# A change to a kernel

A Trainium2 kernel in raw Bass. Each change is traced through the code before it is run; then its result is given, and at the end why.

## The inputs

From the reference program:

~~~python
D_MODEL = 2048
BATCH = 1
SEQ = 256
DEPTH = 2
HEAD_DIM = 128
N_HEADS = D_MODEL // HEAD_DIM
A_Q_HEADS = N_HEADS // 2
A_KV_HEADS = A_Q_HEADS // 4
A_HALF_WINDOW = 128
B_HEADS = N_HEADS - A_Q_HEADS
B_CONFIGS = ((128, 1), (512, 4), (2048, 16))
C_HEADS = N_HEADS
GRID_W = 64
NA_KH = 8
NA_KW = 16
RMS_EPS = 1e-5
NEG = -1e30
A_Q_COLS = A_Q_HEADS * HEAD_DIM
A_KV_COLS = A_KV_HEADS * HEAD_DIM
B_COLS = B_HEADS * HEAD_DIM
AB_WIDTH = A_Q_COLS + B_COLS
AB_SPLITS = (A_Q_COLS,
             A_Q_COLS + A_KV_COLS,
             A_Q_COLS + 2 * A_KV_COLS,
             A_Q_COLS + 2 * A_KV_COLS + B_COLS,
             A_Q_COLS + 2 * A_KV_COLS + 2 * B_COLS,
             A_Q_COLS + 2 * A_KV_COLS + 3 * B_COLS)
AB_IN_COLS = A_Q_COLS + 2 * A_KV_COLS + 3 * B_COLS + AB_WIDTH
C_WIDTH = C_HEADS * HEAD_DIM
C_IN_COLS = 4 * C_WIDTH
DEPTH_2 = 1
POOL_WINDOWS = (2, 4, 8, 16)
POOL_GROUPS = 4
POOL_GROUP_DIM = D_MODEL // 16
GDN_HEAD_DIM = 128
GDN_CONV = 4
def setup_inputs(seed=0):
    out = dict(first_inputs(seed))
    for name, value in second_inputs(seed + 1).items():
        if name != "x":
            out[name + "_2"] = value
    return out
def setup_inputs(seed=0):
    import zlib
    import numpy as np
    out = dict(_drawn_inputs(seed))
    spreads = {}
    factors = {'ln_ab': 7.675,
     'sink_a': 4.877,
     'ln_c': 8.0,
     'rpb_c': 4.262,
     'norm1_w_2': 3.823,
     'pool_b_2': 64.0,
     'gdn_norm_w_2': 23.605,
     'lru_conv_b_2': 10.573,
     'lru_ba_2': 200.0,
     'lru_bx_2': 198.16,
     'norm2_w_2': 12.386,
     'final_norm_w_2': 22.687,
     'pool_scale_2': 7.782}
    for name, (base, spread) in spreads.items():
        noise = np.random.default_rng([zlib.crc32(name.encode()), seed]).standard_normal(out[name].shape)
        drawn = base * np.exp(spread * noise) if base else spread * noise
        out[name] = __import__('jax').numpy.asarray(drawn.astype(out[name].dtype))
    for name, factor in factors.items():
        out[name] = (out[name] * factor).astype(out[name].dtype)
    return out
~~~

## The kernel

This version passes the check below. Parts that the changes do not touch are left out, as marked.

~~~python
from contextlib import ExitStack
import concourse.bass as bass
from concourse import mybir
F32, FR = mybir.dt.float32, mybir.dt.float32r
ALU, ACT, AX_X = mybir.AluOpType, mybir.ActivationFunctionType, mybir.AxisListType.X
P = 128
S = 256
D = 2048
NT = S // P
NK = D // P
PANEL = 512
QK = 4
HEADS = 16
# ... lines 14 to 22 stand in the diff
FFN_GROUPS = 3
N_AB, N_OUT, N_C, N_IN2, N_FFN = 13, 4, 16, 10, 12
AT_AB = 0
AT_OUT_AB = AT_AB + N_AB
AT_C = AT_OUT_AB + N_OUT
AT_OUT_C = AT_C + N_C
# ... lines 29 to 40 left out
AB_BY_TOKEN, C_BY_TOKEN = (5, 8), (2, 5, 8, 11)
LOW_C = N_AB - len(AB_BY_TOKEN)
# ... lines 43 to 48 left out
PR_LN_AB, PR_LN_C, PR_N1, PR_N2 = 0, 16, 32, 48
PR_LRU_CONV, PR_LRU_CB, PR_BA, PR_BX, PR_LAM, PR_PB, PR_PS, PR_GN = 64, 88, 94, 100, 106, 112, 116, 120
PR1 = 121
PR_GDN_CONV = PR1
PR_FFN_CONV = PR1 + 72
PR_END = PR_FFN_CONV + 144
# ... lines 55 to 58 left out
        self.eng, self.sem, self.n = eng, sem, 0
# ... lines 60 to 64 left out
    def link(self, ins):
        self.then(ins)
        self.wait()
def program(nc, a):
    ctx = ExitStack()
    with ctx:
        def sb(name, shape, dt=F32):
            return ctx.enter_context(nc.sbuf_tensor(name, shape, dt))
        def sem(name):
            return ctx.enter_context(nc.semaphore(name))
        resid = sb("resid", [P, NT, D])
        act_x = sb("act_x", [P, NK, 2, S], FR)
        act_hi, act_lo = act_x[:, :, 0, :], act_x[:, :, 1, :]
# ... lines 78 to 80 left out
        work = sb("work", [P, 28, S])
        ident = sb("ident", [P, P])
        params = sb("params", [P, -(-PR_END // 16) * 16])
        sinks = sb("sinks", [P, HEADS])
        small = sb("small", [P, 256])
        gates = sb("gates", [P, 176])
        ones = sb("ones", [P, P])
        token_scale = sb("token_scale", [P, S])
        scale_diag = sb("scale_diag", [P, NT, P])
        squared = sb("squared", [P, NT, PANEL])
        sb("apart", [P, APART])
        with nc.sbuf_tensor("proj", [P, 64, S], F32) as proj:
# ... lines 93 to 95 left out
        ff_hi, ff_lo = ff_x[:, :, 0, :], ff_x[:, :, 1, :]
        acc = ctx.enter_context(nc.psum_tensor("acc", [P, 2, 2 * PANEL], F32))
        aux = ctx.enter_context(nc.psum_tensor("aux", [P, 4, PANEL], F32))
# ... lines 99 to 104 stand in the diff
        low_copied, summed, evacuated = sem("low_copied"), sem("summed"), sem("evacuated")
# ... lines 106 to 108 left out
        scale_diag_ready, scale_mm, scale_out = sem("scale_diag_ready"), sem("scale_mm"), sem("scale_out")
        turned, hi_act, lo_act = sem("turned"), sem("hi_act"), sem("lo_act")
        ones_ready = sem("ones_ready")
        params_turned, params_ready = sem("params_turned"), sem("params_ready")
        z_ready = sem("z_ready")
        v_turned, v_ready = sem("v_turned"), sem("v_ready")
        scores_ready, biased, neg_max, probs_exp = sem("scores_ready"), sem("biased"), sem("neg_max"), sem("probs_exp")
        probs_ready, probs_turned, probs_out = sem("probs_ready"), sem("probs_turned"), sem("probs_out")
        o_ready, o_out, gated, y_hi, y_lo = (sem(n) for n in ("o_ready", "o_out", "gated", "y_hi", "y_lo"))
        bias_landed = [sem(f"bias_landed{b}") for b in range(2)]
        rpb_landed = [sem(f"rpb_landed{b}") for b in range(2)]
        rpb_spread, bias_masked, mask_landed = sem("rpb_spread"), sem("bias_masked"), sem("mask_landed")
# ... lines 121 to 123 left out
        half_done, last_added, last_gain, last_squares, last_var, last_std, last_rstd = (
            sem(n) for n in ("half_done", "last_added", "last_gain", "last_squares", "last_var", "last_std", "last_rstd"))
# ... lines 126 to 149 left out
        T = lambda b: work[:, 2 * b:2 * b + 2, :]
        E = lambda b: work[:, 4 + 2 * b:6 + 2 * b, :]
        PT = lambda b: work[:, 8 + 2 * b:10 + 2 * b, :]
        AB_K = lambda n: 16 + n // 4 if n < 8 else n + 12 if n < 12 else n + 16
        AB_V = lambda n: 18 + n // 4 if n < 8 else n + 16 if n < 12 else n + 20
        key_tile = lambda layer, n: n + 16 if layer else AB_K(n)
        value_tile = lambda layer, n: n + 32 if layer else AB_V(n)
        needs = lambda layer, n: AT_C + 3 * (n // 4) + 3 if layer else AB_NEEDS[n // 4]
# ... lines 158 to 163 stand in the diff
        ss_f, two_var, two_std, two_rstd = small[:, 20:22], small[:, 8:12], small[:, 12:16], small[:, 16:20]
        mx = lambda b: small[:, 8 + 8 * b:10 + 8 * b]
        nm = lambda b: small[:, 10 + 8 * b:12 + 8 * b]
# ... lines 167 to 169 left out
        rden = lambda b: small[:, 26 + 4 * b:28 + 4 * b]
        xt = proj[:, 48:64, :]
# ... lines 172 to 179 left out
        wide = lambda v: v.rearrange("p k n -> p (k n)").rearrange("p (k n) -> p k n", n=S)
# ... lines 181 to 187 stand in the diff
        blocks = lambda first, n: proj[:, first:first + n // 2, :].rearrange("p a (b s) -> p (a b) s", b=2)
# ... lines 189 to 191 left out
        lru_w = wblocks(6, 12)
# ... lines 193 to 198 stand in the diff
        inv_norm = lambda x: small[:, 8 + 8 * x:16 + 8 * x]
# ... lines 200 to 207 left out
        gB, gX, gXT = blocks(Q0, 12), blocks(K0, 12), blocks(V0, 12)
        gU = blocks(CONV0 + 12, 12)
        gBm, gW1 = blocks(CONV0, 12), blocks(GR0, 12)
# ... lines 211 to 231 left out
        def _(sp):
# ... lines 233 to 259 left out
            def load_small():
                for out, src in (
# ... lines 262 to 265 left out
                    sp.dma_start(out, src).then_inc(mid_landed, 16)
            def load_first(c):
                sp.dma_start(wide(raw[:, c]), up_piece(a["w_in_ab"], 0)(c)).then_inc(raw_landed[c], 16)
            def load_xt(i):
# ... lines 270 to 290 stand in the diff
                elif p > 0:
                    load_up(p, a["w_in_ab"], col)
                if p == 2:
                    sp.dma_start(cmask, a["cmask"]).then_inc(mask_landed, 16)
# ... lines 295 to 332 left out
        def _(act):
            chain = Chain(act, act_chain)
            copy = lambda out, in_, **k: nc.scalar.activation(out, in_, ACT.Copy, **k)
            def split(gp, c, first=False):
                act.wait_ge(raw_landed[c], 16 * gp + 16)
                if not first:
                    act.wait_ge(w_used, 4 * gp + c - 1)
                copy(w_hi[:, c % 2], raw[:, c]).then_inc(hi_ready, 1)
# ... lines 341 to 343 left out
            def panel(gp, out, between=None, late=False, flip=0):
                for c in range(4):
                    if c % 2 == 1 and not (late and c == 1):
                        low_to(gp, c // 2, out(c // 2), flip)
                    if c < 2:
                        split(gp, c + 2)
                    else:
                        split(gp + 1, c - 2)
                    if late and c == 1:
                        if gp == AT_IN2:
                            act.wait_ge(resid_normed, 1)
                        low_to(gp, 0, out(0), flip)
                    if between:
                        between(c)
# ... lines 358 to 395 left out
            def sum_into(k, gp0, gain=None, x_hi=None, also=None, last=False, begun=False):
                for i in range(N_OUT):
                    def between(c):
                        if c == 1 and i > 0:
                            summed_squares(k, gp0, i - 1)
                        if c == 2 and i > 0 and x_hi is not None:
                            high_of_x(k, i - 1, gain, x_hi)
                        if also:
                            also(i, c)
                    out_panel(gp0 + i, between, last=last and i == N_OUT - 1, begun=begun and i == 0)
                if x_hi is not None:
                    high_of_x(k, N_OUT - 1, gain, x_hi)
                summed_squares(k, gp0, N_OUT - 1)
                root(k)
            def high_of_x(k, i, gain, x_hi):
# ... lines 411 to 431 stand in the diff
            def exps(layer, n, b):
                n0 = HEADS * layer
                act.wait_ge(neg_max, n0 + n + 1)
# ... lines 435 to 441 stand in the diff
                ins.then_inc(probs_exp, 1)
                if not isinstance(n, int) or n + 2 < HEADS:
                    load_bias(layer, n + 2, b)
            def turn_out(layer, n, b):
                n0 = HEADS * layer
# ... lines 447 to 453 stand in the diff
                        b = c // 2
# ... lines 455 to 458 left out
            def silu(j):
                z = proj[:, Z_TILE + 4 * j:Z_TILE + 4 * j + 4, :]
# ... lines 461 to 467 stand in the diff
                        turn_out(layer, HEADS - 1, 1)
# ... lines 469 to 475 left out
                        high(layer, c - 1)
# ... lines 477 to 482 stand in the diff
                bank = aux[:, 0, 2 * P:2 * P + 24].rearrange("p (t n) -> p t n", t=NT)
                if (p, c) == (0, 0):
                    act.wait_ge(mid_landed, 16 * 8)
                    copy(gw_hi, gate_w).then_inc(gw_high, 1)
# ... lines 487 to 596 left out
            def ffn():
# ... lines 598 to 622 left out
                def last_panels(gp):
# ... lines 624 to 630 left out
                    for c in range(2, 4):
                        act.wait_ge(raw_landed[c], 16 * gp + 16)
                        act.wait_ge(w_used, 4 * gp + c - 3)
                        copy(w_hi[:, c - 2], raw[:, c]).then_inc(hi_ready, 1)
                    summed_squares(4, gp - (N_OUT - 1), N_OUT - 2)
                    for t in range(NT):
# ... lines 637 to 644 stand in the diff
# ... lines 645 to 648 left out
# ... lines 649 to 692 stand in the diff
            for r in range(2):
                for i, (tile, step, head) in enumerate(C_SIX):
                    p = 6 * r + 3 + i
                    hook = None if head is None else attend(1, 8 * r + head)
                    if p in C_BY_TOKEN:
                        out_panel(AT_C + p, hook)
# ... lines 699 to 705 stand in the diff
            sum_into(3, AT_OUT2, PR_N2, ff_hi, begun=True)
            act.dma_start(final_gain, row_of(a["final_norm_w_2"], D)).then_inc(final_landed, 16)
            ffn()
        @block.vector
        def _(dve):
# ... lines 711 to 714 left out
            def split(gp, c):
                dve.wait_ge(hi_ready, 4 * gp + c + 1)
                tt(w_lo[:, c % 2], raw[:, c], w_hi[:, c % 2].bitcast(F32), ALU.subtract).then_inc(lo_ready, 1)
            def panel(gp, out, between=None, before=None, late=False, unfinished=False):
                for c in range(3 if unfinished else 4):
                    if before:
                        before(c)
                    if c == (2 if late else 1):
                        dve.wait_ge(w_used, 4 * gp + 2)
                        out(0)
                    if c == 3:
                        dve.wait_ge(w_used, 4 * gp + 4)
                        out(1)
                    if c < 2:
                        split(gp, c + 2)
                    else:
                        split(gp + 1, c - 2)
                    if between:
                        between(c)
# ... lines 734 to 771 left out
            def diagonal(k, scale):
                if k > 0:
                    dve.wait_ge(scale_mm, k)
                tt(scale_diag[:], ident[:].unsqueeze(1).broadcast_to([P, NT, P]),
# ... lines 776 to 782 stand in the diff
                    if h == 0:
                        scale_row(k)
                    to_tile(tile, h, n)
                return out
# ... lines 787 to 796 left out
            def two_norms(k):
# ... lines 798 to 803 left out
                stt(two_var[:, 2:4], ss_f, 1.0 / D, var, ALU.mult, ALU.add).then_inc(var_ready, 1)
# ... lines 805 to 807 left out
            def low_of_x(k, i, gain, x_hi, x_lo):
# ... lines 809 to 817 stand in the diff
                    def between(c):
                        if c == 2 and i > 0:
# ... lines 820 to 830 stand in the diff
                if layer == 0:
                    dve.wait_ge(bias_landed[b], 16 * (n // 2 + 1))
                else:
# ... lines 834 to 843 stand in the diff
                    ins = ts(nm(b), mx(b), -1.0, None, ALU.mult)
                ins.then_inc(neg_max, 1)
            def normalise(layer, n, b):
                dve.wait_ge(probs_exp, HEADS * layer + n + 1)
                if layer == 0:
                    chain.link(tt(den(b), rs(b), es(b), ALU.add))
                    chain.link(nc.vector.reciprocal(rden(b), den(b)))
# ... lines 851 to 857 stand in the diff
                nc.vector.tensor_copy(proj[:, n, :], aux[:, 2, S:2 * S]).then_inc(o_out, 1)
            def attend(layer, n):
                def between(c):
# ... lines 861 to 867 stand in the diff
# ... lines 868 to 871 left out
            def gate(layer, j):
                dve.wait_ge(z_ready, 4 * layer + j + 1)
                if j == HEADS // 4 - 1:
                    dve.wait_ge(o_out, HEADS * (layer + 1))
                y = proj[:, 4 * j:4 * j + 4, :]
# ... lines 877 to 884 stand in the diff
                        out_out(layer, HEADS - 2)
                        dve.wait_ge(o_out, HEADS * layer + 12)
# ... lines 887 to 1126 left out
            def ffn():
# ... lines 1128 to 1200 left out
                down(FFN_GROUPS - 1, last=True)
# ... lines 1202 to 1223 stand in the diff
            for p in range(1, N_AB - 1):
# ... lines 1225 to 1228 left out
                else:
# ... lines 1230 to 1237 stand in the diff
                for i, (tile, step, head) in enumerate(C_SIX):
# ... lines 1239 to 1256 left out
            token_norm(3, 1e-6)
# ... lines 1258 to 1263 stand in the diff
                tt(resid[:, t, LAST], resid[:, t, LAST], acc[:, 1, t * PANEL:(t + 1) * PANEL], ALU.add
# ... lines 1265 to 1273 stand in the diff
                dve.wait_ge(last_gain, t + 1)
                for piece in PIECES:
                    ts(resid[:, t, piece], x_f[:, t, piece], rstd[:, one], None, ALU.mult).then_inc(out_ready, 1)
        @block.gpsimd
        def _(pool):
# ... lines 1279 to 1286 stand in the diff
                    mask(4 * j + i, i % 2)
# ... lines 1288 to 1302 left out
            for g, d in enumerate(sums):
# ... lines 1304 to 1312 stand in the diff
            first_level(0)
# ... lines 1314 to 1330 left out
        def _(pe):
# ... lines 1332 to 1350 left out
            def panel(gp, x, between=None, ready=None, within=None, amid=None, after_out=False, flip=0):
                for c in range(4):
                    h, r = c // 2, c % 2
                    if r == 0 and after_out:
                        pe.wait_ge(evacuated, 2 * gp - 2 + 2 * h)
                    elif r == 0 and gp > 0:
                        pe.wait_ge(evacuated, 2 * gp - 1 + h)
                    out = lambda j: acc[:, h ^ flip, j * PANEL:(j + 1) * PANEL]
                    pe.wait_ge(hi_ready, 4 * gp + c + 1)
                    for q in range(2):
                        if ready and h == 0:
                            ready(2 * r + q)
                        for j in range(2):
                            for k in range(4 * q, 4 * q + 4):
                                mm(out(j), wide(w_hi[:, c % 2])[:, k, j * P:(j + 1) * P],
                                   x[:, 8 * r + k, :, :].rearrange("p a s -> p (a s)"),
                                   start=(r == 0 and k == 0), stop=False, skip_group_check=True)
                        if within and q == 0:
                            within(c)
                    if amid:
                        amid(c)
                    pe.wait_ge(lo_ready, 4 * gp + c + 1)
                    for j in range(2):
                        for k in range(8):
                            ins = mm(out(j)[:, 0:S], wide(w_lo[:, c % 2])[:, k, j * P:(j + 1) * P],
                                     x[:, 8 * r + k, 0, :], start=False, stop=(r == 1 and k == 7),
                                     skip_group_check=True)
                    ins.then_inc(w_used, 1)
                    if between:
                        between(c)
# ... lines 1381 to 1460 left out
                   ).then_inc(scale_mm, 1)
# ... lines 1462 to 1467 stand in the diff
                def within(c):
                    if k in (1, 3) and c == 0:
                        turn_summed(k, gp0, 3)
# ... lines 1471 to 1477 stand in the diff
                n0 = HEADS * layer
                pe.wait_ge(evacuated, 2 * needs(layer, n))
# ... lines 1480 to 1496 stand in the diff
                n0 = HEADS * layer
                pe.wait_ge(probs_ready, n0 + n + 1)
                if not (isinstance(n, int) and n == 0 and layer == 0):
                    pe.wait_ge(probs_out, n0 + n)
# ... lines 1501 to 1505 left out
            def outputs(layer, n, b):
# ... lines 1507 to 1519 stand in the diff
# ... lines 1520 to 1535 left out
            def attention_layer(layer):
                if layer == 0:
# ... lines 1538 to 1543 stand in the diff
                            panel(p, act_x, hook, flip=flipped(p, AB_BY_TOKEN), after_out=p - 1 in AB_BY_TOKEN)
# ... lines 1545 to 1625 left out
            def middle():
# ... lines 1627 to 1733 left out
                for part in range(2, 6):
# ... lines 1735 to 1748 stand in the diff
            attention_layer(1)
            deproject(AT_OUT_C, N_OUT, ff_hi, ff_lo, lambda c: pe.wait_ge(y_lo, 4 + c + 1),
# ... lines 1751 to 1769 left out
def shape_constants():
# ... lines 1771 to 1777 left out
    bias = np.stack([-slopes[h] * dist + (band if h < A_HEADS else held) for h in range(HEADS)])
    bias = bias.reshape(HEADS, NT, P, S).transpose(0, 2, 1, 3)
# ... lines 1780 to 1786 stand in the diff
# ... lines 1787 to 1796 left out
# ... lines 1797 to 1810 stand in the diff
# ... lines 1811 to 1815 left out
def kernel(**inputs):
# ... lines 1817 to 1819 left out
# ... lines 1820 to 1826 stand in the diff
    return r.results[0]["out"].reshape(1, S, D)
~~~

## The check

Each version is built for the chip and then run in the instruction-level simulator with its race detector on. The run must end, and the outputs must be finite and agree with the reference within bounds. A version can fail by a data race, a semaphore race, a deadlock, NaN or inf, wrong values, a read of memory that it has not written, or a refusal by the build. The simulator fills memory that was never written with NaN and refuses most reads of bytes that still belong to an earlier tile.

## Change 1, to the kernel above

~~~diff
--- before.py
+++ after.py
@@ -14,9 +14,10 @@
 A_HEADS = 8
 SCALE = float(P) ** -0.5
 NEG = -1e30
-GRID_W = 64
+GRID_W, GRID_H = 64, 4
+KEYS, KEYS_AT = 160, 96
+DIAGONALS = 79
 RPB_H, RPB_W = 15, 31
-RPB = RPB_H * RPB_W
 GDN_H = 6
 LRU_B = 6
 POOL_G = 4
@@ -99,6 +100,7 @@
         rpb_rows = a["rpb_rows"]
         x_landed = [sem(f"x_landed{i}") for i in range(4)]
         xt_landed = [sem(f"xt_landed{i}") for i in range(4)]
+        gain_landed = sem("gain_landed")
         const_landed, sinks_landed = sem("const_landed"), sem("sinks_landed")
         raw_landed = [sem(f"raw_landed{c}") for c in range(4)]
         hi_ready, lo_ready, w_used = sem("hi_ready"), sem("lo_ready"), sem("w_used")
@@ -158,6 +160,16 @@
         Vn = lambda b: work[:, 20 + b, :].rearrange("p (k d) -> p k d", k=NT)
         bias = lambda b: work[:, 22 + 2 * b:24 + 2 * b, :]
         cmask = work[:, 26:28, :]
+        flat_work, flat_aux = work[:].rearrange("p a s -> p (a s)"), aux[:].rearrange("p a s -> p (a s)")
+        def windows(flat, tile):
+            at, skip = (tile * S, 0) if tile == 0 else (tile * S - 192, 192)
+            return flat[:, at:at + 2 * (S + KEYS_AT)].rearrange("p (t s) -> p t s", t=NT)[:, :, skip:skip + KEYS]
+        window = lambda t: slice(t * KEYS_AT, t * KEYS_AT + KEYS)
+        keys_of = lambda layer, t: window(t) if layer else slice(0, S)
+        by_column = lambda v: v.rearrange("p (r c) -> p c r", r=GRID_H)
+        in_columns = lambda v: v.rearrange("p (c r) -> p c r", r=GRID_H)
+        from_columns = lambda v: v.rearrange("p a (c r) -> p a r c", r=GRID_H)
+        in_rows = lambda v: v.rearrange("p a (r c) -> p a r c", r=GRID_H)
         ss, var, std, rstd = small[:, 0:2], small[:, 2:4], small[:, 4:6], small[:, 6:8]
         parts = gates[:, 156:164].rearrange("p (t i) -> p t i", t=NT)
         parts_f = gates[:, 164:172].rearrange("p (t i) -> p t i", t=NT)
@@ -181,7 +193,7 @@
         flipped = lambda p, by_token: sum(p > v for v in by_token) % 2
         ahead = lambda p, by_token: sum(p > v for v in by_token)
         by_head = lambda bank, t: acc[:, bank, t * PANEL:(t + 1) * PANEL].rearrange("p (a d) -> p a d", a=4)
-        turned_v = lambda layer, n: layer == 0 and n < A_HEADS
+        turned_v = lambda layer, n: layer == 0 and n < A_HEADS and n % 4 == 0
         token_v = lambda layer, n: proj[:, value_tile(layer, n), :].rearrange("p (k d) -> p k d", k=NT)
         halves = lambda h: acc[:, h, :].rearrange("p (j a s) -> p j a s", j=2, a=2)
         tiles = lambda first, n: proj[:, first:first + n, :]
@@ -193,6 +205,7 @@
         counts = work[:, 12:16, :]
         pool_a, pool_b = work[:, 16:20, :], work[:, 0:3, :]
         gate_w = small[:, 64:256]
+        first_gain = small[:, 64:64 + NK]
         gw_hi, gw_lo = ff_hi[:, 0, 0:192], ff_hi[:, 1, 0:192]
         gates_t = work[0:12, 5, :]
         diag = work[:, 16:20, :]
@@ -270,21 +283,22 @@
                 sp.dma_start(xt[:, 4 * i:4 * i + 4, :],
                              a["xt"][i * PANEL:(i + 1) * PANEL, :].rearrange("(k p) s -> p k s", p=P)
                              ).then_inc(xt_landed[i], 16)
-            sp.dma_start(ident[:], a["ident"]).then_inc(const_landed, 16)
-            for i in range(3):
-                rows = a[f"rows{i}"]
-                sp.dma_start(work[0:rows.shape[0], i, 0:P], rows).then_inc(const_landed, 16)
+            sp.dma_start(first_gain, a["ln_ab_cols"]).then_inc(gain_landed, 16)
             load_first(0)
             load_xt(1)
             load_xt(2)
             load_first(1)
             load_xt(3)
+            sp.dma_start(ident[:], a["ident"]).then_inc(const_landed, 16)
+            for i in range(3):
+                rows = a[f"rows{i}"]
+                sp.dma_start(work[0:rows.shape[0], i, 0:P], rows).then_inc(const_landed, 16)
+            load_first(2)
             load_x(0)
             load_x(1)
-            load_first(2)
+            load_first(3)
             load_x(2)
             load_x(3)
-            load_first(3)
             for p, (col, _) in enumerate(AB_PANELS):
                 if p in AB_BY_TOKEN:
                     load_down(p, a["w_in_ab"], col)
@@ -411,21 +425,21 @@
                 act.wait_ge(turned, 4 * k + i - 3)
                 for j in range(4):
                     kb = 4 * i + j
-                    ins = copy(x_hi[:, kb, :], aux[:, 2 * (i % 2) + j // 2, (j % 2) * S:(j % 2 + 1) * S],
-                               scale=params[:, gain + kb:gain + kb + 1])
+                    out, x = x_hi[:, kb, :], aux[:, 2 * (i % 2) + j // 2, (j % 2) * S:(j % 2 + 1) * S]
+                    if k == 1:
+                        out, x = in_columns(out), by_column(x)
+                    ins = copy(out, x, scale=params[:, gain + kb:gain + kb + 1])
                 ins.then_inc(hi_act, 1)
             def load_bias(layer, n, b):
                 if layer == 0:
                     act.dma_start(bias(b), a["bias_ab"][n]).then_inc(bias_landed[b], 16)
                 else:
                     for t in range(NT):
-                        for r in range(2):
-                            row = 7 - 2 * t - r
-                            src = bass.AP(tensor=rpb_rows.tensor,
-                                          offset=n * (GRID_W * RPB) + row * RPB_W + 15,
-                                          ap=[[RPB - 1, GRID_W], [RPB_W, 4], [1, GRID_W]])
-                            act.dma_start(bias(b)[r * GRID_W:(r + 1) * GRID_W, t, :]
-                                          .rearrange("p (a k) -> p a k", a=4), src).then_inc(rpb_landed[b], 16)
+                        src = bass.AP(tensor=rpb_rows.tensor,
+                                      offset=n * (32 * GRID_H * DIAGONALS * GRID_H) + (39 - 8 * t) * GRID_H,
+                                      ap=[[(GRID_H * DIAGONALS - 1) * GRID_H, 32], [DIAGONALS * GRID_H, GRID_H],
+                                          [1, KEYS]])
+                        act.dma_start(bias(b)[:, t, window(t)], src).then_inc(rpb_landed[b], 16)
             def first_biases(i, c):
                 if c == 3 and 1 <= i <= 2:
                     load_bias(1, i - 1, i - 1)
@@ -435,7 +449,8 @@
                 if not (isinstance(n, int) and n < 2 and layer == 0):
                     act.wait_ge(probs_turned, n0 + n - 1)
                 for t in range(NT):
-                    ins = nc.scalar.activation(E(b)[:, t, :], T(b)[:, t, :], ACT.Exp, bias=nm(b)[:, t:t + 1],
+                    keys = keys_of(layer, t)
+                    ins = nc.scalar.activation(E(b)[:, t, keys], T(b)[:, t, keys], ACT.Exp, bias=nm(b)[:, t:t + 1],
                                                accum_out=rs(b)[:, t:t + 1])
                 if layer == 0:
                     ins = nc.scalar.activation(es(b), nm(b), ACT.Exp, bias=sinks[:, bass.ds(n, 1)])
@@ -447,7 +462,10 @@
                 act.wait_ge(probs_turned, n0 + n + 1)
                 if not (isinstance(n, int) and n < 2 and layer == 0):
                     act.wait_ge(o_ready, n0 + n - 1)
-                copy(PT(b), aux[:, 3, :].rearrange("p (k s) -> p k s", k=NT)).then_inc(probs_out, 1)
+                if layer == 0:
+                    copy(PT(b), aux[:, 3, :].rearrange("p (k s) -> p k s", k=NT)).then_inc(probs_out, 1)
+                else:
+                    copy(windows(flat_work, 8 + 2 * b), windows(flat_aux, 6)).then_inc(probs_out, 1)
             def attend(layer, n):
                 def between(c):
                     if c % 2 == 0:
@@ -461,7 +479,10 @@
                 nc.scalar.activation(z, z, ACT.Silu).then_inc(z_ready, 1)
             def high(layer, j):
                 act.wait_ge(gated, 4 * layer + j + 1)
-                copy(ff_hi[:, 4 * j:4 * j + 4, :], proj[:, 4 * j:4 * j + 4, :]).then_inc(y_hi, 1)
+                out, y = ff_hi[:, 4 * j:4 * j + 4, :], proj[:, 4 * j:4 * j + 4, :]
+                if layer == 1:
+                    out, y = in_rows(out), from_columns(y)
+                copy(out, y).then_inc(y_hi, 1)
             def finish(layer, gp):
                 def between(c):
                     if c == 0:
@@ -477,6 +498,7 @@
                 panel(gp, tile_pair(Z_TILE + 12), between)
                 act.wait_ge(evacuated, 2 * (gp + 1))
                 silu(3)
+                split(gp + 1, 2)
                 high(layer, 3)
             def mixers(p, c):
                 f = nc.scalar.activation
@@ -637,8 +659,10 @@
                         act.wait_ge(last_added, t + 1)
                         nc.scalar.activation(squared[:, t, :], resid[:, t, LAST], ACT.Square,
                                              accum_out=parts[:, t, N_OUT - 1:N_OUT]).then_inc(last_squares, 1)
-                        act.wait_ge(last_var, t + 1)
-                        nc.scalar.activation(std[:, t:t + 1], var[:, t:t + 1], ACT.Sqrt).then_inc(last_std, 1)
+                        act.wait_ge(last_var, 1)
+                        act.wait_ge(last_squares, t + 1)
+                        nc.scalar.activation(std[:, t:t + 1], parts[:, t, N_OUT - 1:N_OUT], ACT.Sqrt,
+                                             bias=var[:, t:t + 1], scale=1.0 / D).then_inc(last_std, 1)
                         act.wait_ge(last_rstd, t + 1)
                         copy(resid[:, t, LEFT], x_f[:, t, LEFT], scale=rstd[:, t:t + 1]).then_inc(out_left, 1)
                         act.wait_ge(out_left, t + 1)
@@ -649,44 +673,55 @@
                 group(FFN_GROUPS - 1, last=True)
             act.dma_start(xt[:, 0:4, :], a["xt"][0:PANEL, :].rearrange("(k p) s -> p k s", p=P)).then_inc(xt_landed[0], 16)
             act.dma_start(sinks[:, 0:A_HEADS], row_of(a["sink_a"], A_HEADS)).then_inc(sinks_landed, 16)
-            act.wait_ge(params_turned, 3)
-            copy(params[:, 0:PR_END], acc[:, 1, 0:PR_END]).then_inc(params_ready, 1)
-            act.wait_ge(params_ready, 1)
             def first_high(i):
                 act.wait_ge(xt_landed[i], 16)
                 for kb in range(4 * i, 4 * i + 4):
-                    ins = copy(act_hi[:, kb, :], xt[:, kb, :], scale=params[:, PR_LN_AB + kb:PR_LN_AB + kb + 1])
+                    ins = copy(act_hi[:, kb, :], xt[:, kb, :], scale=first_gain[:, kb:kb + 1])
                 ins.then_inc(hi_act, 1)
             def first_squares(i):
                 act.wait_ge(x_landed[i], 16)
                 squares_of(0, i)
+            act.wait_ge(ones_ready, 1)
+            nc.scalar.activation(std, ones[:, 0:NT], ACT.Sqrt).then_inc(chain.sem, 1)
+            chain.n += 1
+            act.wait_ge(gain_landed, 16)
             first_high(0)
             split(0, 0, first=True)
             first_high(1)
             first_high(2)
             split(0, 1, first=True)
             first_high(3)
-            first_squares(0)
-            first_squares(1)
             def last_of_x(c):
                 if c == 0:
+                    first_squares(0)
+                    first_squares(1)
+                elif c == 1:
                     first_squares(2)
                     first_squares(3)
                     root(0)
             panel(AT_AB, tile_pair(AB_PANELS[0][1]), last_of_x, late=True)
-            act.dma_start(rpb_rows, bass.AP(tensor=a["rpb_c"].tensor, offset=0,
-                                            ap=[[RPB, HEADS], [0, GRID_W], [1, RPB]])).then_inc(rpb_spread, 16)
+            def parameters(c):
+                if c == 0:
+                    act.wait_ge(params_turned, 3)
+                    copy(params[:, 0:PR_END], aux[:, 2, 0:PR_END]).then_inc(params_ready, 1)
+                    act.wait_ge(params_ready, 1)
             for b in range(2):
                 load_bias(0, b, b)
             for p in range(1, N_AB - 1):
+                if p == 3:
+                    wide_row = GRID_H * DIAGONALS * GRID_H
+                    act.dma_start(rpb_rows, bass.AP(tensor=a["rpb_diagonals"].tensor, offset=0,
+                                                    ap=[[wide_row, HEADS], [0, 32], [1, wide_row]])).then_inc(rpb_spread, 16)
                 hook = attend(0, AB_FIRST_HEAD[p]) if p in AB_FIRST_HEAD else None
+                if p == 1:
+                    hook = parameters
                 if p in AB_BY_TOKEN:
                     out_panel(AT_AB + p, hook)
                 else:
                     panel(AT_AB + p, tile_pair(AB_PANELS[p][1]), hook, flip=flipped(p, AB_BY_TOKEN))
             finish(0, AT_AB + N_AB - 1)
             act.wait_ge(rpb_spread, 16)
-            sum_into(1, AT_OUT_AB, PR_LN_C, act_hi, first_biases)
+            sum_into(1, AT_OUT_AB, PR_LN_C, act_hi, first_biases, begun=True)
             for p in range(2):
                 panel(AT_C + p, tile_pair(16 * p))
             out_panel(AT_C + 2)
@@ -699,7 +734,7 @@
                     else:
                         panel(AT_C + p, tile_pair(step * r + tile), hook, flip=flipped(p, C_BY_TOKEN))
             finish(1, AT_C + N_C - 1)
-            sum_into(2, AT_OUT_C, PR_N1, act_hi)
+            sum_into(2, AT_OUT_C, PR_N1, act_hi, begun=True)
             for p in range(N_IN2):
                 panel(AT_IN2 + p, tile_pair(4 * IN2_PANELS[p]), lambda c: mixers(p, c), late=p == 0)
             middle()
@@ -776,7 +811,10 @@
                    scale.unsqueeze(2).broadcast_to([P, NT, P]), ALU.mult).then_inc(scale_diag_ready, 1)
             def scale_row(k):
                 dve.wait_ge(scale_mm, k + 1)
-                nc.vector.tensor_copy(token_scale[:], aux[:, 1, 0:S]).then_inc(scale_out, 1)
+                out, row = token_scale[:], aux[:, 1, 0:S]
+                if k == 1:
+                    out, row = in_columns(out), by_column(row)
+                nc.vector.tensor_copy(out, row).then_inc(scale_out, 1)
                 dve.wait_ge(scale_out, k + 1)
             def first_out(k, tile, n):
                 def out(h):
@@ -809,9 +847,11 @@
                 dve.wait_ge(hi_act, 4 * k + i + 1)
                 for j in range(4):
                     kb = 4 * i + j
-                    ins = stt(x_lo[:, kb, :], aux[:, 2 * (i % 2) + j // 2, (j % 2) * S:(j % 2 + 1) * S],
-                              params[:, gain + kb:gain + kb + 1], x_hi[:, kb, :].bitcast(F32),
-                              ALU.mult, ALU.subtract)
+                    out, hi = x_lo[:, kb, :], x_hi[:, kb, :].bitcast(F32)
+                    x = aux[:, 2 * (i % 2) + j // 2, (j % 2) * S:(j % 2 + 1) * S]
+                    if k == 1:
+                        out, hi, x = in_columns(out), in_columns(hi), by_column(x)
+                    ins = stt(out, x, params[:, gain + kb:gain + kb + 1], hi, ALU.mult, ALU.subtract)
                 ins.then_inc(lo_act, 1)
             def out_panels(k, gp0, out, gain, x_hi, x_lo, begun=False):
                 for i in range(N_OUT):
@@ -820,11 +860,9 @@
                             low_of_x(k, i - 1, gain, x_hi, x_lo)
                     out_panel(gp0 + i, lambda: out(i), between, begun=begun and i == 0)
                 low_of_x(k, N_OUT - 1, gain, x_hi, x_lo)
-            def v_out(layer, n, b):
-                dve.wait_ge(v_turned, HEADS * layer + n + 1)
-                if not (isinstance(n, int) and n < 2 and layer == 0):
-                    dve.wait_ge(o_ready, HEADS * layer + n - 1)
-                nc.vector.tensor_copy(Vn(b), aux[:, 2, 0:S].rearrange("p (k d) -> p k d", k=NT)).then_inc(v_ready, 1)
+            def v_out(n):
+                dve.wait_ge(v_turned, n // 4 + 1)
+                nc.vector.tensor_copy(Vn(n // 4), aux[:, 2, 0:S].rearrange("p (k d) -> p k d", k=NT)).then_inc(v_ready, 1)
             def bias_and_max(layer, n, b):
                 n0 = HEADS * layer
                 dve.wait_ge(scores_ready, n0 + n + 1)
@@ -834,10 +872,13 @@
                     dve.wait_ge(bias_masked, n + 1)
                 if not (isinstance(n, int) and n < 2 and layer == 0):
                     dve.wait_ge(probs_exp, n0 + n - 1)
-                stt(T(b), aux[:, b, :].rearrange("p (t s) -> p t s", t=NT), SCALE, bias(b),
-                    ALU.mult, ALU.add).then_inc(biased, 1)
+                scores, s, bias_ = T(b), aux[:, b, :].rearrange("p (t s) -> p t s", t=NT), bias(b)
+                if layer == 1:
+                    scores, s, bias_ = (windows(flat_work, 2 * b), windows(flat_aux, 2 * b),
+                                        windows(flat_work, 22 + 2 * b))
+                stt(scores, s, SCALE, bias_, ALU.mult, ALU.add).then_inc(biased, 1)
                 dve.wait_ge(biased, n0 + n + 1)
-                chain.link(nc.vector.tensor_reduce(mx(b), T(b), AX_X, ALU.max))
+                chain.link(nc.vector.tensor_reduce(mx(b), scores, AX_X, ALU.max))
                 if layer == 0:
                     ins = ts(nm(b), mx(b), sinks[:, bass.ds(n, 1)], -1.0, ALU.max, ALU.mult)
                 else:
@@ -851,7 +892,8 @@
                 else:
                     chain.link(nc.vector.reciprocal(rden(b), rs(b)))
                 for t in range(NT):
-                    ins = ts(E(b)[:, t, :], E(b)[:, t, :], rden(b)[:, t:t + 1], None, ALU.mult)
+                    probs = E(b)[:, t, keys_of(layer, t)]
+                    ins = ts(probs, probs, rden(b)[:, t:t + 1], None, ALU.mult)
                 ins.then_inc(probs_ready, 1)
             def out_out(layer, n):
                 dve.wait_ge(o_ready, HEADS * layer + n + 1)
@@ -861,7 +903,7 @@
                     b = c // 2
                     if c % 2 == 0:
                         if turned_v(layer, n + b):
-                            v_out(layer, n + b, b)
+                            v_out(n + b)
                         bias_and_max(layer, n + b, b)
                         if not (isinstance(n, int) and n < 2):
                             out_out(layer, n + b - 2)
@@ -877,8 +919,11 @@
                 tt(y, y, proj[:, Z_TILE + 4 * j:Z_TILE + 4 * j + 4, :], ALU.mult).then_inc(gated, 1)
             def low(layer, j):
                 dve.wait_ge(y_hi, 4 * layer + j + 1)
-                tt(ff_lo[:, 4 * j:4 * j + 4, :], proj[:, 4 * j:4 * j + 4, :], ff_hi[:, 4 * j:4 * j + 4, :].bitcast(F32),
-                   ALU.subtract).then_inc(y_lo, 1)
+                four = slice(4 * j, 4 * j + 4)
+                out, y, hi = ff_lo[:, four, :], proj[:, four, :], ff_hi[:, four, :].bitcast(F32)
+                if layer == 1:
+                    out, y, hi = in_rows(out), from_columns(y), in_rows(hi)
+                tt(out, y, hi, ALU.subtract).then_inc(y_lo, 1)
             def finish(layer, gp, n):
                 def between(c):
                     if c == 0:
@@ -1202,22 +1247,22 @@
                 chain.n = base + 8 * FFN_GROUPS
             nc.vector.memset(ones[:], 1.0).then_inc(ones_ready, 1)
             chain.link(nc.vector.memset(sinks[:, A_HEADS:HEADS], NEG))
-            dve.wait_ge(const_landed, 16 * 4)
-            dve.wait_ge(params_ready, 1)
+            dve.wait_ge(gain_landed, 16)
             def first_low(i):
                 dve.wait_ge(hi_act, i + 1)
                 for kb in range(4 * i, 4 * i + 4):
-                    ins = stt(act_lo[:, kb, :], xt[:, kb, :], params[:, PR_LN_AB + kb:PR_LN_AB + kb + 1],
+                    ins = stt(act_lo[:, kb, :], xt[:, kb, :], first_gain[:, kb:kb + 1],
                               act_hi[:, kb, :].bitcast(F32), ALU.mult, ALU.subtract)
                 ins.then_inc(lo_act, 1)
             first_low(0)
+            first_low(1)
             split(0, 0)
-            first_low(1)
             first_low(2)
+            first_low(3)
             split(0, 1)
-            first_low(3)
             def first_norm(c):
-                if c == 0:
+                if c == 1:
+                    dve.wait_ge(const_landed, 16 * 4)
                     token_norm(0, 1e-5)
             panel(AT_AB, first_out(0, AB_PANELS[0][1], 0), first_norm, late=True)
             dve.wait_ge(sinks_landed, 16)
@@ -1230,8 +1275,14 @@
                     panel(AT_AB + p, lambda h: to_tile(tile, h, p - ahead(p, AB_BY_TOKEN), flip), **hooks)
             finish(0, AT_AB + N_AB - 1, LOW_C - 1)
             out_panels(1, AT_OUT_AB, lambda i: add_resid(i, i % 2), PR_LN_C, act_hi, act_lo)
+            chain.link(nc.vector.memset(work[:, 4:8, :].rearrange("p (b t) s -> p b (t s)", b=2)[:, :, KEYS:KEYS_AT + S], 0.0))
             token_norm(1, 1e-5)
-            panel(AT_C, first_out(1, 0, LOW_C))
+            def scales_by_column(c):
+                if c == 2:
+                    rows = token_scale[:].rearrange("p (t n) -> p t n", t=NT)
+                    chain.link(tt(scale_diag[:], rows, ident[:].unsqueeze(1).broadcast_to([P, NT, P]), ALU.mult))
+                    chain.link(nc.vector.tensor_reduce(rstd, scale_diag[:], AX_X, ALU.add))
+            panel(AT_C, first_out(1, 0, LOW_C), scales_by_column)
             panel(AT_C + 1, lambda h: to_tile(16, h, LOW_C + 1))
             out_panel(AT_C + 2, lambda: to_tokens(32, 0))
             for r in range(2):
@@ -1258,6 +1309,8 @@
             ffn()
             dve.wait_ge(x_f_ready, 2 * N_OUT - 1)
             dve.wait_ge(squares, 4 * 4 + 3)
+            chain.link(nc.vector.tensor_reduce(ss, parts[:, :, 0:N_OUT - 1], AX_X, ALU.add))
+            ts(var, ss, 1.0 / D, 1e-6, ALU.mult, ALU.add).then_inc(last_var, 1)
             for t in range(NT):
                 one = slice(t, t + 1)
                 dve.wait_ge(half_done, t + 1)
@@ -1265,9 +1318,6 @@
                    ).then_inc(last_added, 1)
                 dve.wait_ge(last_added, t + 1)
                 tt(x_f[:, t, LAST], resid[:, t, LAST], final_gain[:, LAST], ALU.mult).then_inc(last_gain, 1)
-                dve.wait_ge(last_squares, t + 1)
-                chain.link(nc.vector.tensor_reduce(ss[:, one], parts[:, t, :], AX_X, ALU.add))
-                ts(var[:, one], ss[:, one], 1.0 / D, 1e-6, ALU.mult, ALU.add).then_inc(last_var, 1)
                 dve.wait_ge(last_std, t + 1)
                 nc.vector.reciprocal(rstd[:, one], std[:, one]).then_inc(last_rstd, 1)
                 dve.wait_ge(last_rstd, t + 1)
@@ -1279,8 +1329,9 @@
             chain = Chain(pool, pool_chain)
             copy = nc.gpsimd.tensor_copy
             def mask(n, b):
-                pool.wait_ge(rpb_landed[b], 64 * (n // 2 + 1) if isinstance(n, int) else n * 32 + (64 - 32 * b))
-                nc.gpsimd.tensor_tensor(bias(b), bias(b), cmask, ALU.add).then_inc(bias_masked, 1)
+                pool.wait_ge(rpb_landed[b], 32 * (n // 2 + 1) if isinstance(n, int) else n * 16 + (32 - 16 * b))
+                values = windows(flat_work, 22 + 2 * b)
+                nc.gpsimd.tensor_tensor(values, values, windows(flat_work, 26), ALU.add).then_inc(bias_masked, 1)
             pool.wait_ge(mask_landed, 16)
             with pool.Fori(0, HEADS // 4) as j:
                 for i in range(4):
@@ -1304,9 +1355,8 @@
                 ins = tt(d, d, u[:, g, :], sub)
             ins.then_inc(pool_d, 1)
             def level(g, mask):
-                for i in range(4):
-                    ins = tt(gBm[:, 4 * g + i, :], gB[:, 4 * g + i, :], mask, mul)
-                return ins
+                return tt(gBm[:, 4 * g:4 * g + 4, :], gB[:, 4 * g:4 * g + 4, :],
+                          mask.unsqueeze(1).broadcast_to([P, 4, P]), mul)
             def first_level(g):
                 pool.wait_ge(gram_masked, 2 * g + 2)
                 level(g, const(M_LEVEL)).then_inc(level_first, 1)
@@ -1462,6 +1512,14 @@
             def warm_up(n):
                 for i in range(n):
                     mm(acc[:, 0, 0:P], ones[:], ones[:], start=True, stop=True)
+            def turn_params():
+                pe.wait_ge(const_landed, 16 * 4)
+                at = 0
+                for i in range(3):
+                    n = a[f"rows{i}"].shape[0]
+                    nc.tensor.transpose(aux[:, 2, at:at + n], work[0:n, i, 0:P], ident[0:n, 0:n]
+                                        ).then_inc(params_turned, 1)
+                    at += n
             def first_of(k, gp0=0):
                 def ready(quarter):
                     pe.wait_ge(lo_act, 4 * k + quarter + 1)
@@ -1471,7 +1529,9 @@
                 def amid(c):
                     if k == 2 and c == 0:
                         turn_summed(k, gp0, 3)
-                    if c == (2 if k in (0, 2) else 1):
+                    if k == 0 and c == 2:
+                        turn_params()
+                    if c == (3 if k == 0 else 2 if k == 2 else 1):
                         spread_scale(k)
                 return {"ready": ready, "within": within, "amid": amid, "after_out": k > 0}
             def turn_v_and_scores(layer, n, b):
@@ -1480,17 +1540,17 @@
                 q, k, v = proj[:, n, :], proj[:, key_tile(layer, n), :], proj[:, value_tile(layer, n), :]
                 early = lambda m: isinstance(n, int) and n < m and layer == 0
                 if turned_v(layer, n):
-                    if not early(1):
-                        pe.wait_ge(v_ready, n0 + n)
-                    if not early(3):
-                        pe.wait_ge(o_out, n0 + n - 2)
+                    if n > 0:
+                        pe.wait_ge(v_ready, n // 4)
+                        pe.wait_ge(o_out, n - 2)
                     for t in range(NT):
                         ins = nc.tensor.transpose(aux[:, 2, t * P:(t + 1) * P], v[:, t * P:(t + 1) * P], ident[:])
                     ins.then_inc(v_turned, 1)
                 if not early(2):
                     pe.wait_ge(biased, n0 + n - 1)
                 for t in range(NT):
-                    ins = mm(aux[:, b, t * S:(t + 1) * S], q[:, t * P:(t + 1) * P], k,
+                    keys = keys_of(layer, t)
+                    ins = mm(aux[:, b, t * S + keys.start:t * S + keys.stop], q[:, t * P:(t + 1) * P], k[:, keys],
                              start=(t == 0), stop=True, skip_group_check=True)
                 ins.then_inc(scores_ready, 1)
             def turn_probs(layer, n, b):
@@ -1507,13 +1567,15 @@
                 n0 = HEADS * layer
                 pe.wait_ge(probs_out, n0 + n + 1)
                 values = token_v(layer, n)
-                if turned_v(layer, n):
-                    pe.wait_ge(v_ready, n0 + n + 1)
-                    values = Vn(b)
+                if layer == 0 and n < A_HEADS:
+                    pe.wait_ge(v_ready, n // 4 + 1)
+                    values = Vn(n // 4)
                 if not (isinstance(n, int) and n == 0 and layer == 0):
                     pe.wait_ge(o_out, n0 + n)
                 for k in range(NT):
-                    ins = mm(aux[:, 2, S:2 * S], values[:, k, :], PT(b)[:, k, :], start=(k == 0), stop=(k == 1))
+                    seen = keys_of(layer, k)
+                    ins = mm(aux[:, 2, S + seen.start:S + seen.stop], values[:, k, :], PT(b)[:, k, seen],
+                             start=(k == 0), stop=(k == 1), skip_group_check=True)
                 ins.then_inc(o_ready, 1)
             def attend(layer, n):
                 def between(c):
@@ -1538,6 +1600,8 @@
                     panel(0, act_x, **first_of(0))
                     for p in range(1, N_AB - 1):
                         hook = attend(0, AB_FIRST_HEAD[p]) if p in AB_FIRST_HEAD else None
+                        if p == 2:
+                            pe.wait_ge(params_ready, 1)
                         if p in AB_BY_TOKEN:
                             token_panel(p, flipped(p, AB_BY_TOKEN), hook)
                         else:
@@ -1735,14 +1799,7 @@
                     out_part(1, part)
             pe.wait_ge(ones_ready, 1)
             warm_up(16)
-            pe.wait_ge(const_landed, 16 * 4)
-            at = 0
-            for i in range(3):
-                n = a[f"rows{i}"].shape[0]
-                nc.tensor.transpose(acc[:, 1, at:at + n], work[0:n, i, 0:P], ident[0:n, 0:n]
-                                    ).then_inc(params_turned, 1)
-                at += n
-            warm_up(18)
+            warm_up(11)
             attention_layer(0)
             deproject(AT_OUT_AB, N_OUT, ff_hi, ff_lo, lambda c: pe.wait_ge(y_lo, c + 1),
                       between=turning(1, AT_OUT_AB))
@@ -1780,7 +1837,8 @@
     col = np.arange(GRID_W)
     start = np.clip(col - 8, 0, GRID_W - 16)
     inside = (col[None, :] >= start[:, None]) & (col[None, :] < start[:, None] + 16)
-    cmask = np.tile(np.where(inside, 0.0, NEG), (2, NT * 4))
+    by_column = np.repeat(np.repeat(np.where(inside, 0.0, NEG), GRID_H, 0), GRID_H, 1)
+    cmask = by_column.reshape(NT, P, S).transpose(1, 0, 2)
     q = np.arange(P)
     level = [(q[:, None] // (2 * b) == q[None, :] // (2 * b)) & (q[:, None] % (2 * b) >= b) & (q[None, :] % (2 * b) < b)
              for b in (1, 2, 4, 8, 16, 32, 64)]
@@ -1797,14 +1855,19 @@
 def lay_out(x):
     import numpy as np
     rows = lambda *names: np.concatenate([np.reshape(x[n], (-1, P)) for n in names])
+    rpb = np.reshape(x["rpb_c"], (HEADS, RPB_H, RPB_W))
+    diagonals = np.zeros((HEADS, GRID_H, DIAGONALS, GRID_H), np.float32)
+    for q in range(GRID_H):
+        diagonals[:, q, 24:24 + RPB_W, :] = rpb[:, 7 - q:7 - q + GRID_H, :].transpose(0, 2, 1)
     ffn_taps = np.reshape(x["ffn_conv_w_2"], (3, -1, P))
     return {
         "x": np.reshape(x["x"], (S, D)),
         "xt": np.ascontiguousarray(np.reshape(x["x"], (S, D)).T),
+        "ln_ab_cols": np.ascontiguousarray(np.reshape(x["ln_ab"], (NK, P)).T),
         **{n: np.ascontiguousarray(x[n][0]) for n in (
             "w_in_ab", "w_out_ab", "w_in_c", "w_out_c", "w_in_2", "w_out_2", "ffn_up_2", "ffn_down_2",
             "sink_a", "gdn_a_log_2", "gdn_dt_bias_2", "pool_w_2", "lru_wa_2", "lru_wx_2")},
-        "rpb_c": np.ascontiguousarray(x["rpb_c"]),
+        "rpb_diagonals": diagonals,
         "ln_f": np.ascontiguousarray(x["ln_f"]),
         "final_norm_w_2": np.ascontiguousarray(x["final_norm_w_2"]),
         "rows0": rows("ln_ab", "ln_c", "norm1_w_2", "norm2_w_2", "lru_conv_w_2", "lru_conv_b_2", "lru_ba_2",
@@ -1820,7 +1883,7 @@
     nc = bacc.Bacc("TRN2", target_bir_lowering=False, num_devices=1, dynamic_dma_scratch_size=1024)
     arrays = lay_out({k: np.asarray(v) for k, v in inputs.items()})
     a = {k: nc.dram_tensor(f"in_{k}", v.shape, F32, kind="ExternalInput").ap() for k, v in arrays.items()}
-    a["rpb_rows"] = nc.dram_tensor("scratch_rpb_rows", (HEADS, GRID_W, RPB), F32, kind="Internal").ap()
+    a["rpb_rows"] = nc.dram_tensor("scratch_rpb_rows", (HEADS, 32, GRID_H * DIAGONALS * GRID_H), F32, kind="Internal").ap()
     a["out"] = nc.dram_tensor("out", (S, D), F32, kind="ExternalOutput").ap()
     program(nc, a)
     r = run_bass_kernel_spmd(nc, [{f"in_{k}": v for k, v in arrays.items()}], core_ids=[0])
~~~

### Trace

1. Hunks in order.
 - Constants: KEYS 160, KEYS_AT 96, DIAGONALS 79. New semaphore `gain_landed`. New views `windows`, `window`, `by_column`, `in_columns`, `from_columns`.
 - `turned_v` only for n = 0 and 4. `first_gain` is `small[:, 64:80]`.
 - SP load order. Column permutation in `high_of_x`, `low_of_x`, `scale_row`, `high`, `low`.
 - Bias loads: 2 DMAs per head. Exp, normalise, scores and outputs work on windows.
 - ACT `finish` gains `split(gp + 1, 2)`, with `begun=True` after it. The last norm's variance is split in two. Parameter transposes move to `aux` bank 2.
 - `v_out` loses its `o_ready` wait. DVE zeroes part of E and rebuilds `rstd`. Pool mask windows and `level` change. Host arrays change.

2. Window arithmetic. For tile 0, `windows` slices 0:704 into two rows of 352 and takes 0:160, giving 0..159 and 352..511 (t=1, keys 96..255). For tile 26, at = 6464 and the end is 7168 = 28*256, exactly the end of `work`; the values start at 6656 and 7008. For `flat_aux` tile 6, at = 1344 and the end is 2048, with values at 1536 and 1888, both in bank 3. Tile 2 starts at 512, bank 1. All in bounds.

3. Do 160 keys cover each query tile? Tile 0 holds grid columns 0..31; column 31 sees 23..38, so the last key is 4*38+3 = 155. Tile 1 starts at column 32, which sees 24 onward, key 96. Transposed: key columns 0..31 are seen by query columns up to 39 (queries below 160), and key columns 32..63 by query columns from 25 (query 100, above 96). `PT(b)[:, k, seen]` is enough.

4. Bias addressing. The element is c'*1260 + q*316 + (39-8t)*4 + i, so the diagonal is 39-8t+kcw-c'. The wanted value is 24+15+(24t+kcw)-(32t+c'), the same. The range is 31-31 = 0 to 39+39 = 78, inside 79. The row is `rpb[:, 7 - q:7 - q + GRID_H, :]`, as the old `7 - 2t - r + a`. The destination is [128,160] and the source [32,4,160]: equal element counts and equal walking order. Whether the builder wants equal shapes is not printed. The new 3-D host `cmask` depends on the dictionary left out.

5. Counts: 2 DMAs of 16 give 32 per head. Pool waits for `n * 16 + (32 - 16 * b)`: n=0 gives 32, n=1 b=1 gives 32, n=14 gives 256 = 32*8, n=15 gives 256. Exact. `rpb_spread` is waited for before the first layer-1 bias load.

6. Does the transpose read stale E? `E(b)[:, t, keys]` leaves t=0 keys 160..255 and t=1 keys 0..95. The memset covers flat 160:352 of each pair in `work[:, 4:8]`, exactly those bytes. DVE has copied all layer-0 outputs by then, which follow PE's reads of E. `chain.link` waits for the memset, and layer-1 exps follow DVE's later `neg_max`. Normalise touches only the windows. Zeros stay; no NaN.

7. PSUM bits. In outputs, k=0 with start covers 0..159; k=1 without start covers 96..255. By the Trainium skill's PSUM page, start clears the whole 2 KiB bank's bits, so 96..159 accumulate and 160..255 overwrite. Scores: t=1 writes 352..511 on clear bits. Correct.

8. First panel, for deadlock. ACT slot 1 issues `split(0, 3)` (w_used 2), then squares 2,3 and `root(0)`. DVE slot 1 splits c=3, then runs `token_norm(0)`. PE at c=3 has hi_ready 4 and spreads the scale before lo_ready 4, which DVE gave in slot 1. DVE's `out(0)` in slot 2 waits for `scale_mm`, reached because PE needs no evacuation at gp 0. No cycle. `turn_params` writes `aux` bank 2, while the scale uses bank 1.

9. Who makes params before use? ACT copies in panel 1 c==0 after params_turned 3, 337 columns within 512. PE waits for `params_ready` before panel 2, so bank 2 is not reused early. DVE's first printed params read, `low_of_x` with k=1, waits for `hi_act`, which follows ACT's copy. The row tiles `work[:, 0:3]` are overwritten by T only after later scores from PE. `first_gain` has `gain_landed` on ACT and DVE; `gate_w` reloads those bytes later, by `load_small`, whose waits are left out.

10. V. `v_out(4)` no longer waits for `o_ready`. Vn(0) and Vn(1) are never rewritten, so the buffer hazard is gone. Could DVE read `aux[:, 2, 0:S]` while PE writes outputs(2) in the same bank? If outputs(2) were issued after `turn_v(4)`, nothing printed would order them. The body of PE's `between` is left out. DVE does `out_out(n + b - 2)` in the even slot of head n+b, and `finish` has ACT `turn_out` of head 15 and DVE `out_out` of head 14. This fits outputs(m-2) in the preceding odd slot, before `turn_v(m)`. Then v_turned covers outputs(2), and outputs(3) waits for o_out 3, which DVE gives after `v_out(4)`. This stays the largest residue.

11. ACT `finish` now waits for w_used 4(gp+1)+1 before `high(layer, 3)`. PE's next work is `deproject`, which at c=0 calls ready(0), needing y_lo 4 * layer + 1 only. That comes from high 0, issued before, and `silu(3)` precedes the split. c=0 completes and ACT goes on to high 3, which c=3 needs. `begun=True` drops the duplicate split, as at AT_OUT2.

12. Permutation. x and token_scale enter C in column order, q, k, v and z share it, and `high`/`low` restore rows. The token V panel needs `rstd` in that order: `scales_by_column` sums token_scale times ident, giving rstd[p,t] = scale[128t+p], with each step linked. scale_diag is free, since `scale_row` waited for `scale_mm`. `low` has three free dims per operand, and the Trainium skill's DVE operand page gives `s3s3d3_tt` three 3-D patterns.

13. Last norm. `squares` 19 covers pieces 0..2, `ss` is [P,2], and var is ss/D plus eps. ACT waits for `last_var` 1 and its own `last_squares` t+1, then takes sqrt(part/D + var). Same sum as before. The early Sqrt writes `std` from `ones` after `ones_ready` and keeps the chain count in step.

14. Pool's `level` is the same product with a broadcast mask, SBUF only. The host `cmask` repeats each entry 4x4 to 256x256, tile t on partitions, matching the score layout.

15. No fault is established. The riskiest new access is `v_out(4)` in bank 2, closed by `dve.wait_ge(v_turned, n // 4 + 1)` if outputs(2) precedes the transpose. Next come the bias DMA's unequal shapes. The forecast is a pass.

Verdict before the run: it passes the check (chance of passing: 77 in 100).

### Result

The version failed with a data race.

~~~text
PsumBankConflict: PSUM bank conflict (core 0): DVE READ(aux) and the earlier PE WRITE(aux) both use PSUM bank 6, partitions 0-31, and nothing orders them: the earlier instruction is PE instruction #611 and engine DVE is only synchronized with PE instructions through #603.
Prior Instruction I-6625 :  PE Matmult out=[dt.float32@aux_set+1280:[[2048, 128], [1, 256]]] in=[dt.float32@work_set+2304:[[7168, 128], [1, 256]], dt.float32@work_set+5248:[[7168, 128], [1, 128]]] start_tensor_calc=False stop_tensor_calc=True tile_size=(128, 128) tile_position=(0, 0)  update:S[o_ready]++1
Current Instruction I-2903 : DVE TensorCopy wait:S[v_turned]>=2 out=[dt.float32@work_set+5376:[[7168, 128], [1, 256]]] in=[dt.float32@aux_set+1024:[[2048, 128], [1, 256]]]  update:S[v_ready]++1
~~~

## Trying a fix

Step 10 found this. PE #611 is the last matmul of `outputs(2)`: its operands are `Vn(0)` and `PT(0)`, its update `o_ready`. The DVE read in `v_out(4)` knows PE only through #603. It needs `o_ready` 3, which the removed wait gave.

~~~diff
--- before.py
+++ after.py
@@ -863,4 +863,6 @@
             def v_out(n):
                 dve.wait_ge(v_turned, n // 4 + 1)
+                if n > 0:
+                    dve.wait_ge(o_ready, n - 1)
                 nc.vector.tensor_copy(Vn(n // 4), aux[:, 2, 0:S].rearrange("p (k d) -> p k d", k=NT)).then_inc(v_ready, 1)
             def bias_and_max(layer, n, b):
~~~

`v_out(4)` now starts after `outputs(2)`. `outputs(3)` still waits for `o_out` 3, given after this copy. `outputs(2)` needs `v_ready` 1 and `o_out` 2, both earlier, so no cycle shows; the kernel before the change held the same wait for head 4. Later `o_ready` increments follow the counted ones. The main risk is a fault in layer 1's windows or the column order that this race hid. Chance of passing: 86 in 100.

The patched version passed the check.

The run confirms that the restored wait closes the race and that the new order makes no cycle; the patched version was not run on a chip. It cures the fault: `o_ready` 3 ends head 2's output before `v_out(4)` reads the bank. Head 0 needs no such wait. The copy can no longer overlap that output, which the shared bank forbids anyway. Turning V only at heads 0 and 4 is kept.

## Why change 1 failed

The deciding rule comes from the message and the Trainium skill's PSUM page: two engines collide on a bank and quadrant even at disjoint columns. Before the change, `v_out` held the bank safe with its second wait, `HEADS * layer + n - 1`. If the two accesses overlap, a chip raises `PSUM_COLLISION` and the reader may get wrong data (not run).

The trace in hindsight. Step 10 found the right place and the right pair, then went wrong by preferring "outputs(m-2) in the preceding odd slot, before `turn_v(m)`". That order was inferred from the position of `out_out` and from `finish`, neither of which fixes PE's order. The body of PE's `between` is left out, so the order is read from the message: DVE's read waits for `v_turned` 2 and is synchronized with PE only through #603, while the last matmul of `outputs(2)` is #611. So the step's conclusion that `v_turned` covers `outputs(2)` is false. Its statement that the buffer hazard is gone holds for `Vn`, but it gave the deleted wait only that one job.

The head-4 transposes wait through `o_out` n - 2, which is 2 and says nothing of head 2. No other printed wait orders DVE's read after head 2's output write. Step 15 made the closing conditional ("if outputs(2) precedes the transpose") and still forecast a pass. The window, bias and count arithmetic of steps 2, 4 and 5 and the PSUM bits of step 7 stand on recount.

To carry over. When a change deletes a wait because its buffer is no longer reused, also check the PSUM bank the instruction reads or writes: the wait's value may order it after another engine's access to other columns of that bank.
